# A change to a kernel

A Trainium2 kernel in raw Bass. Each change is traced through the code before it is run; then its result is given, and at the end why.

## The inputs

From the reference program:

~~~python
D_MODEL = 1024
BATCH = 1
SEQ = 512
DEPTH = 1
CONV_WIDTH = 512
CONV_KERNEL = 31
N_HEADS = 8
QK_NOPE_DIM = 64
QK_ROPE_DIM = 32
V_HEAD_DIM = 64
Q_LORA_RANK = 384
KV_LORA_RANK = 256
ROPE_THETA = 10000.0
Q_BLOCK = 128
QK_HEAD_DIM = QK_NOPE_DIM + QK_ROPE_DIM
MLA_WIDTH = N_HEADS * V_HEAD_DIM
D_FF = 2816
FFN_KERNEL = 3
N_BRANCHES = 2
NORM_EPS = 1e-6
IN_SPLITS = (2 * CONV_WIDTH, Q_LORA_RANK, KV_LORA_RANK, QK_ROPE_DIM, N_BRANCHES * D_MODEL)
D_IN = 2 * CONV_WIDTH + Q_LORA_RANK + KV_LORA_RANK + QK_ROPE_DIM + N_BRANCHES * D_MODEL
ATT_HEADS = 8
ATT_HEAD_DIM = 128
KV_LATENT = 256
IDX_HEADS = 8
IDX_DIM = 64
TOPK_MAX = 256
ATT_SCALE = ATT_HEAD_DIM ** -0.5
INDEX_SCALE = (IDX_HEADS ** -0.5) * (IDX_DIM ** -0.5)
DN_HEADS = 8
DN_DK = 128
DN_DV = 128
CONV_WIDTH_2 = 4
CHUNK = 64
N_GROUPS = 4
EXPERTS_PER_GROUP = 8
N_EXPERTS = N_GROUPS * EXPERTS_PER_GROUP
EXPERT_TOPK = 2
EXPERT_FF = 512
MOE_BLOCK = 128
LN_EPS = 1e-5
RMS_EPS = 1e-6
N_IN = sum(COL_SIZES)
def setup_inputs(seed=0):
    out = dict(first_inputs(seed))
    for name, value in second_inputs(seed + 1).items():
        if name != "x":
            out[name + "_2"] = value
    return out
def setup_inputs(seed=0):
    import zlib
    import numpy as np
    out = dict(_drawn_inputs(seed))
    spreads = {}
    factors = {'norm1_g': 4.662,
     'conv_dw_b': 3.056,
     'conv_ln_g': 4.217,
     'conv_ln_b': 4.872,
     'b_conv_out': 3.364,
     'q_norm_g': 8.0,
     'kv_norm_g': 8.0,
     'norm2_g': 3.224,
     'ffn_dw_b': 3.06,
     'b_ada_2': 3.941,
     'kv_norm_g_2': 8.0,
     'dn_norm_g_2': 26.552}
    for name, (base, spread) in spreads.items():
        noise = np.random.default_rng([zlib.crc32(name.encode()), seed]).standard_normal(out[name].shape)
        drawn = base * np.exp(spread * noise) if base else spread * noise
        out[name] = jnp.asarray(drawn.astype(out[name].dtype))
    for name, factor in factors.items():
        out[name] = (out[name] * factor).astype(out[name].dtype)
    return out
~~~

## The kernel

This version passes the check below. Parts that the changes do not touch are left out, as marked.

~~~python
from contextlib import ExitStack
import numpy as np
import concourse.bass as bass
from concourse import mybir
ACT = mybir.ActivationFunctionType
ALU = mybir.AluOpType
AX = mybir.AxisListType
F32 = mybir.dt.float32
I32 = mybir.dt.int32
U32 = mybir.dt.uint32
P = 128
S = 512
TT = S // P
D = 1024
DT = D // P
CW, CK = 512, 31
CT = CW // P
HPAD = CK // 2
H1, NOPE, ROPE, VD = 8, 64, 32, 64
QR, KVR = 384, 256
FF = 2816
FT = FF // P
RING = 4
CHUNK = 32
BANKS = 8
EPS = 1e-6
TWO_PI = 2.0 * np.pi
class Plan:
    def __init__(self):
        self.blocks = []
        self.jobs = []
        self.number = {}
        self.emptied = {}
        self.count = {"act": 0, "dve": 0}
        self.first = {}
        self.last_user = {}
    def weights(self, blocks):
        at = len(self.blocks)
        self.blocks += blocks
        return at
    def align(self, n):
        while len(self.blocks) % CHUNK + n > CHUNK:
            self.blocks.append(None)
# ... lines 44 to 58 left out
def column_blocks(weight, rows, cols):
    return [(weight, k, cols) for k in range(rows // P)]
def span(a, n=P):
    return ("cols", a, n)
def make_plan():
    p = Plan()
    plan_first(p)
    plan_second(p)
    while len(p.blocks) % CHUNK:
        p.blocks.append(None)
    return p
# ... lines 70 to 150 left out
def experts_array(inputs):
    gate, up = inputs["w_gate_2"][0], inputs["w_up_2"][0]
    half = EF // 2
    both = np.concatenate([gate[:, :, :half], up[:, :, :half], gate[:, :, half:], up[:, :, half:]], axis=2)
    out = np.zeros((NE, 3, P, CHUNK * P), np.float32)
    for i, (w, tiles) in enumerate(((both[:, :D // 2], 4), (both[:, D // 2:], 4), (inputs["w_down_2"][0], 4))):
        out[:, i] = w.reshape(NE, tiles, P, -1).transpose(0, 2, 1, 3).reshape(NE, P, -1)
    return out
def stream_array(inputs, plan):
    n = len(plan.blocks) // CHUNK
    out = np.zeros((n, P, CHUNK, P), np.float32)
    for i, b in enumerate(plan.blocks):
        if b is not None:
            out[i // CHUNK, :, i % CHUNK] = block_array(inputs, b)
    return out.reshape(n, P, CHUNK * P)
def columns(a, tiles):
    return a.reshape(tiles, P).T
VECS = {}
def vec_layout():
    at = 0
    for name, n in (("norm1_g", 8), ("conv_dw_w", CT * CK), ("conv_dw_b", CT), ("conv_ln_g", CT),
                    ("conv_ln_b", CT), ("b_conv_out", 8), ("q_norm_g", 3), ("kv_norm_g", 2),
                    ("norm2_g", 8), ("ffn_dw_w", 2 * FT * 3), ("ffn_dw_b", 2 * FT),
                    ("norm_f_g", 8), ("freq", 1), ("phase", 1), ("turn", 1),
                    ("b_ada_2", 48), ("kv_norm_g_2", 2), ("conv_w_2", 24 * 4),
                    ("dn_norm_g_2", 1), ("ln_g_2", 8), ("ln_b_2", 8)):
        VECS[name] = (at, n)
        at += n
    return at
NVEC = vec_layout()
def vec_array(inputs):
    out = np.zeros((P, NVEC), np.float32)
    def put(name, a):
        at, n = VECS[name]
        out[:, at:at + n] = a
    def flat(name):
        return inputs[name].reshape(inputs[name].shape[-1])
# ... lines 188 to 205 left out
class Core:
    def __init__(self, nc, ctx, plan, args):
# ... lines 208 to 210 left out
        self.ps = ctx.enter_context(nc.psum_tensor("banks", [P, BANKS, 512], F32))
# ... lines 212 to 216 left out
        self.arena = self.sb("arena", [P, ARENA])
# ... lines 218 to 221 left out
        rows = nc.dram_tensor("expert_rows", [NB * SLOTS, D], F32, kind="Internal").ap()
        results = nc.dram_tensor("expert_results", [NB * SLOTS, D], F32, kind="Internal").ap()
        self.x_spill = nc.dram_tensor("first_result", [P, TT, D], F32, kind="Internal").ap()
        self.mod_rows = nc.dram_tensor("modulation_rows", [6, D], F32, kind="Internal").ap()
        self.y_spill = nc.dram_tensor("attention_result", [P, DT, S], F32, kind="Internal").ap()
# ... lines 227 to 229 left out
    def sb(self, name, shape, dt=F32):
        return self.ctx.enter_context(self.nc.sbuf_tensor(name, shape, dt))
    def sem(self, name):
        if name not in self.sems:
            self.sems[name] = self.ctx.enter_context(self.nc.semaphore(name))
        return self.sems[name]
    def vec(self, name, i=0):
        at = VECS[name][0] + i
        return self.vecs[:, at:at + 1]
    def view(self, at, *shape):
        n = int(np.prod(shape))
        assert at + n <= ARENA, (at, n)
        v = self.arena[:, at:at + n]
        if len(shape) == 2:
            return v.rearrange("p (a b) -> p a b", a=shape[0])
        if len(shape) == 3:
            return v.rearrange("p (a b c) -> p a b c", a=shape[0], b=shape[1])
        return v
    def bank(self, name, i):
        return self.ps[:, self.plan.number[name, i] % BANKS, :]
    def reused(self, name, i):
        return self.plan.number[name, i] >= BANKS
    def bank_free(self, name, i):
        return self.put_away(*self.plan.jobs[self.plan.number[name, i] - BANKS][:2])
    def finished(self, name, i):
        return self.sem("job_done"), self.plan.number[name, i] + 1
    def put_away(self, name, i):
        who, value = self.plan.emptied[name, i]
        return self.sem("emptied_" + who), value
    def landed(self, at):
        n = at // CHUNK
        return self.sem(f"weights{n % RING}"), 16 * (n // RING + 1)
    def weight(self, at, n=1):
        o = at % CHUNK * P
        return self.ring[:, at // CHUNK % RING, o:o + n * P]
    def emptied(self, who, name, i):
        self.given[who] += 1
        assert self.plan.emptied[name, i] == (who, self.given[who]), (name, i, who)
        return self.sem("emptied_" + who)
ARENA = 34936 + 64
X_, H_, BIG_ = 0, 4096, 8192
U_ = BIG_ + FT * S
CV_ = U_ + CT * (S + CK - 1)
C_ = CV_ + CT * S
SQ_ = C_ + 3072
RS_ = SQ_ + 4 * S
TAB_ = RS_ + S
TMP_ = TAB_ + S
O_ = TMP_ + 6 * S
SM_ = O_ + 2048
def load_weights(c, sp):
    for n in range(len(c.plan.blocks) // CHUNK):
        if n >= RING:
            sp.wait_ge(c.sem("job_done"), c.plan.last_user[n - RING] + 1)
        sp.dma_start(c.ring[:, n % RING, :], c.args["stream"][n]).then_inc(c.sem(f"weights{n % RING}"), 16)
# ... lines 285 to 294 left out
    def gemm(name, i, rhs, tiles, ready=None):
        if c.reused(name, i):
            pe.wait_ge(*c.bank_free(name, i))
        bank, at = c.bank(name, i), c.plan.first[name, i]
        for k in range(tiles):
            if k == 0 or (at + k) % CHUNK == 0:
                pe.wait_ge(*c.landed(at + k))
            if ready:
                pe.wait_ge(c.sem(ready), k + 1)
            m = pe.matmul(bank, c.weight(at + k), rhs(k), start=k == 0, stop=k == tiles - 1)
        m.then_inc(c.sem("job_done"), 1)
    def column_sum(name, k, tiles):
        if k == 0 and c.reused(name, 0):
            pe.wait_ge(*c.bank_free(name, 0))
        squares[0] += 1
        pe.wait_ge(c.sem("squares"), squares[0])
        m = pe.matmul(c.bank(name, 0), c.ones[:, :], sq[:, k % 4, :], start=k == 0, stop=k == tiles - 1)
        m.then_inc(c.sem("job_done") if k == tiles - 1 else sq_used, 1)
    def column_sums(name, tiles):
        for k in range(tiles):
            column_sum(name, k, tiles)
# ... lines 316 to 418 left out
    def squares(source, tiles, before=lambda k: None, tables=False):
        for k in range(tiles):
            if tables and k == tiles - 1:
                a.activation(nmax[:, 3:4], eps, ACT.Sqrt)
            before(k)
            if k >= 4:
                used[0] += 1
                a.wait_ge(c.sem("squares_used"), used[0])
            a.activation(sq[:, k % 4, :], source(k), ACT.Square).then_inc(c.sem("squares"), 1)
        used[0] += tiles - 1 - max(tiles - 4, 0)
    def root(name, width, out=None):
        a.wait_ge(*c.finished(name, 0))
        bank = c.bank(name, 0)
        a.activation(rstd if out is None else out, bank, ACT.Sqrt, bias=eps, scale=1.0 / width) \
            .then_inc(c.emptied("act", name, 0), 1)
# ... lines 434 to 556 left out
    def rows_times_root(out, source, gain, tiles, name, root):
        for k in range(tiles):
            v.scalar_tensor_tensor(out[:, k, :], source[:, k, :], c.vec(gain, k), root, ALU.mult, ALU.mult) \
                .then_inc(c.sem(name), 1)
# ... lines 561 to 607 left out
    def rotate(bank, out, scale):
        v.scalar_tensor_tensor(out[64:96], bank[64:96], scale, tab[64:96], ALU.mult, ALU.mult)
        m = v.scalar_tensor_tensor(tmp[64:96, 5, :], bank[96:P], scale, tab[96:P], ALU.mult, ALU.mult)
        return m
# ... lines 612 to 726 left out
def first_pool(c, g):
    kT, kr = c.view(BIG_ + 4096, H1, S), c.view(C_ + 5 * S, S)
    g.wait_ge(c.sem("kr_turned"), 1)
    for h in range(H1):
        g.tensor_copy(kT[64:96, h, :], kr[64:96]).then_inc(c.sem("kr_spread"), 1)
HA, AD = 8, 128
CKV = 256
IH, ID = 8, 64
TOPK = 128
ATT_SCALE = AD ** -0.5
INDEX_SCALE = IH ** -0.5 * ID ** -0.5
DH = 8
NE, NG, EG, EF = 32, 4, 8, 512
SLOTS = 64
OVER = 16
NB = NE + OVER
ALPHA = 2.0 ** 0.25
LN_EPS = 1e-5
SET_ASIDE = -1e30
FUTURE = -1e38
TAKEN = -3e38
C_QA = 0
C_CK = C_QA + HA * AD
C_QI = C_CK + CKV
C_KI = C_QI + IH * ID
C_WI = C_KI + ID
C_DN = C_WI + IH
C_A = C_DN + 3 * D
C_B = C_A + DH
C_Z = C_B + DH
C_G = C_Z + D
DC_ORDER = tuple(range(8, 16)) + tuple(range(8)) + tuple(range(16, 24))
BLK = 32
def decays_at(i):
    return {10: (0, 2), 11: (4, 6), 12: (1, 3), 13: (5, 7)}.get(i, ())
def queries_at(i):
    return {13: (0, 2), 14: (4, 6), 16: (1, 3), 17: (5, 7)}.get(i, ())
def turns_x(i):
    return i % 4 == 2 and i < HA * TT
def place(b):
    return b // 2 + 4 * (b % 2)
# ... lines 768 to 814 left out
    def merge_32(pair):
        for b in pair:
            p.job("P0", b, "dve")
        for b in pair:
            p.job("vt", b, "dve")
    def merge_32_done(pair):
        for b in pair:
            p.job("Y0", b, "act")
            p.job("X0", b, "dve")
    def merge_64(pair):
        for b in pair:
            p.job("P1", b, "dve")
        for b in pair:
            p.job("Y1", b, "act")
# ... lines 829 to 873 left out
QI_, KI_, CK_, MADD_ = B0, B0 + 2048, B0 + 2560, B0 + 3584
QA_, KH_, VH_ = B0 + 5632, B0 + 9728, B0 + 13824
Y_, YT_, PB_ = B0 + 17920, B0 + 19968, B0 + 24064
RS2_ = PB_ + 2048
Q_, K_, V_, BA_ = B0, B0 + 4096, B0 + 8192, B0 + 12288
QE_, ST_, MSK_ = BA_ + 8192, BA_ + 9216, BA_ + 10240
M_, QK_, W_ = X_, BA_, BA_ + 4096
# ... lines 881 to 884 left out
TP_ = MSK_
MASK_32, MASK_64, TRI, TRI_STRICT = 5, 6, 7, 8
GATE1_, GS_, BS_ = QE_, ST_, MSK_
AG_, AB_ = H_ + 2 * D, H_ + 3 * D
LN_S, MV_S, ROOT_S, RSTD_S = 0, 48, 56, 60
# ... lines 890 to 892 left out
SQ_S, SK_S, RK_S, BK_S, BV_S, SO_S = WI_S, ARAW_S, TMP_S, TMP2_S, NALOG_S, DTB_S
SMALL = 576
def squares_view(c, i):
    return c.view((W_ + 1024, W_ + 1536, QE_, QE_ + 512)[i % 4], S)
def decay_view(c, b):
    return c.view(V_ + 512 * place(b), S)
def tokens(small, at):
    return small[:, at:at + 32].rearrange("p (t h) -> p t h", t=TT)
def sums(c, pe, name, tiles, source, counted, squares, used=True):
    pe.wait_ge(*c.bank_free(name[0], name[1]))
    bank = c.bank(name[0], name[1])
    for k in range(tiles):
        squares[0] += 1
        pe.wait_ge(c.sem(counted), squares[0])
        m = pe.matmul(bank, c.ones[:, :], source(k), start=k == 0, stop=k == tiles - 1)
        m.then_inc(c.sem("job_done") if k == tiles - 1 else c.sem("squares2_used"), 1)
# ... lines 909 to 917 left out
    def gemm(name, i, rhs, tiles, ready=None):
        if c.reused(name, i):
            pe.wait_ge(*c.bank_free(name, i))
        bank, at = c.bank(name, i), c.plan.first[name, i]
        for k in range(tiles):
            if k == 0 or (at + k) % CHUNK == 0:
                pe.wait_ge(*c.landed(at + k))
            if ready:
                pe.wait_ge(c.sem(ready), k + 1)
            m = pe.matmul(bank, c.weight(at + k), rhs(k), start=k == 0, stop=k == tiles - 1)
        m.then_inc(c.sem("job_done"), 1)
# ... lines 929 to 1018 left out
    def heads(b):
        return range(4 * (b % 2), 4 * (b % 2) + 4)
    def each(name, b, f):
        pe.wait_ge(*c.bank_free(name, b))
        bank = c.bank(name, b)
        for j, hd in enumerate(heads(b)):
            m = f(bank[:, j * P:(j + 1) * P], j, hd)
        m.then_inc(done, 1)
    def mm(out, lhsT, rhs, start=True, stop=True):
        return pe.matmul(out, lhsT, rhs, start=start, stop=stop)
    def ts(b):
        return slice(b // 2 * P, b // 2 * P + P)
    def pairs(at, b):
        return c.view(at + 512 * (b % 2), 4, P)
    def solved(at, b):
        return c.view(at + 512 * b, 4, P)
# ... lines 1035 to 1062 left out
    def merge_32(pair):
        for b in pair:
            pe.wait_ge(c.sem("unit"), 2 * TT)
            pe.wait_ge(c.sem("expanded"), b + 1)
            each("P0", b, lambda o, j, hd: mm(o, solved(M_, b)[:, j, :], pairs(Y0_, b)[:, j, :]))
        for b in pair:
            pe.wait_ge(c.sem("qkv_silu"), 16 + 4 * (b % 2) + 4)
            each("vt", b, lambda o, j, hd: pe.transpose(o, v_[:, hd, ts(b)], c.ident[:, :]))
    def merge_32_done(pair):
        for b in pair:
            pe.wait_ge(*c.put_away("P0", b))
            each("Y0", b, lambda o, j, hd: mm(o, pairs(X0_, b)[:, j, :], pairs(PP_, b)[:, j, :]))
            each("X0", b, lambda o, j, hd: mm(o, pairs(PP_, b)[:, j, :], pairs(X0_, b)[:, j, :]))
    def merge_64(pair):
        for b in pair:
            pe.wait_ge(*c.put_away("Y0", b))
            each("P1", b, lambda o, j, hd: mm(o, solved(M_, b)[:, j, :], pairs(Y1_, b)[:, j, :]))
        for b in pair:
            pe.wait_ge(*c.put_away("X0", b))
            pe.wait_ge(*c.put_away("P1", b))
            each("Y1", b, lambda o, j, hd: mm(o, pairs(X1_, b)[:, j, :], pairs(PP_, b)[:, j, :]))
# ... lines 1084 to 1107 left out
            def out(o, j, hd):
                mm(o, q[:, hd, ts(b)], st[:, hd, :], stop=False)
                return mm(o, solved(QK_, b)[:, j, :], v_[:, hd, ts(b)], start=False)
# ... lines 1111 to 1130 left out
    def out_gemm(i):
        t, f = i // 2, i % 2
        pe.wait_ge(*c.bank_free("wo2", i))
        bank, at = c.bank("wo2", i), c.plan.first["wo2", i]
        for k in range(DT):
            if DT * k % CHUNK == 0:
                pe.wait_ge(*c.landed(at + DT * k))
            m = pe.matmul(bank, mg[:, k, t * P:(t + 1) * P], c.weight(at + DT * k + 4 * f, 4),
                          start=k == 0, stop=k == DT - 1)
        m.then_inc(done, 1)
    def turn_h3(t):
        for f in range(2):
            pe.wait_ge(*c.bank_free("ht", 2 * t + f))
            bank = c.bank("ht", 2 * t + f)
            pe.wait_ge(c.sem("h3"), 2 * t + f + 1)
            for g_ in range(4):
                k = 4 * f + g_
                m = pe.transpose(bank[:, g_ * P:(g_ + 1) * P], htok[:, t, k * P:(k + 1) * P], c.ident[:, :])
            m.then_inc(done, 1)
    def router(t):
        pe.wait_ge(*c.bank_free("rt", t))
        bank, turned = c.bank("rt", t), h3_turned(c, t)
        pe.wait_ge(c.sem("route_weights"), 16)
        for k in range(DT):
            if k % 4 == 0:
                pe.wait_ge(*c.put_away("ht", 2 * t + k // 4))
            m = pe.matmul(bank[:, 0:36], turned[:, k, :], c.route_w[:, k, :], start=k == 0, stop=k == DT - 1)
        m.then_inc(done, 1)
# ... lines 1159 to 1178 left out
def h3_turned(c, t):
    return c.view(H_ + t % 2 * D, DT, P)
# ... lines 1181 to 1188 left out
    sem = c.sem
    def put(name, i, out, func=ACT.Copy, cols=512, **kw):
        a.wait_ge(*c.finished(name, i))
        bank = c.bank(name, i)
        a.activation(out, bank[:, 0:cols], func, **kw).then_inc(c.emptied("act", name, i), 1)
# ... lines 1194 to 1259 left out
    def pairs(at, b):
        return c.view(at + 512 * (b % 2), S)
    def decay_exps(b):
        upper, lower = c.view(QK_ + 512 * b, S), c.view(A5_ + 512 * (place(b) % 2), S)
        a.wait_ge(c.sem("decays"), place(b) + 1)
        put("gb", b, decay_view(c, b), ACT.Exp)
        a.activation(upper, upper, ACT.Exp)
        a.activation(lower, lower, ACT.Exp, scale=-1.0).then_inc(sem("decay_exps"), 1)
    def compact(b):
        m = c.view(M_ + 512 * b, 4, P)
        out = c.view(AC_, BLK, 32).rearrange("p s h -> p h s")
        a.wait_ge(c.sem("unit"), place(b) + 1)
        for r in range(0, P, BLK):
            last = a.activation(out[r:r + BLK, 4 * b:4 * b + 4, :], m[r:r + BLK, :, r:r + BLK], ACT.Copy)
        last.then_inc(sem("compacted"), 1)
    def expand(b):
        a.wait_ge(c.sem("inverse"), 1)
        if b >= 2:
            a.wait_ge(*c.finished("X0", b - 2))
        for at, of in ((Y0_, YC_), (X0_, XC_)):
            out = c.view(at + 512 * (b % 2), 4, P)
            blocks = c.view(of, BLK, 32).rearrange("p s h -> p h s")
            for r in range(0, P, BLK):
                last = a.activation(out[r:r + BLK, :, r:r + BLK], blocks[r:r + BLK, 4 * b:4 * b + 4, :], ACT.Copy)
        last.then_inc(sem("expanded"), 1)
# ... lines 1285 to 1323 left out
    def merge_32_done(pair):
        for b in pair:
            put("Y0", b, pairs(Y1_, b))
    def merge_64(pair):
        for b in pair:
            put("Y1", b, pairs(Y1_, b))
# ... lines 1330 to 1374 left out
    def root(t):
        a.wait_ge(c.sem("var_known"), t + 1)
        a.activation(sm[:, ROOT_S + t:ROOT_S + t + 1], sm[:, MV_S + 2 * t + 1:MV_S + 2 * t + 2], ACT.Sqrt,
                     bias=c.cons[:, 1:2]).then_inc(sem("rooted"), 1)
    def put_h3(i):
        put("ht", i, c.view(H_ + i // 2 % 2 * D + i % 2 * 512, 512))
# ... lines 1381 to 1400 left out
    sm, sem = c.small, c.sem
# ... lines 1402 to 1488 left out
    def per_head(table, b):
        g0 = 4 * (b % 2)
        return tokens(sm, table)[:, b // 2, g0:g0 + 4].unsqueeze(2).to_broadcast([P, 4, P])
    def per_token(table, b, j):
        at = table + 8 * (b // 2) + 4 * (b % 2) + j
        return sm[:, at:at + 1]
    def wide(bank):
        return bank.rearrange("p (j q) -> p j q", j=4)
    def pairs(at, b):
        return c.view(at + 512 * (b % 2), 4, P)
    def part(rows, b):
        g0 = 4 * (b % 2)
        return rows[:, g0:g0 + 4, b // 2 * P:b // 2 * P + P]
    def decays(b):
        v.wait_ge(*c.finished("gb", b))
        bank = c.bank("gb", b)
        upper, lower = c.view(QK_ + 512 * b, 4, P), pairs(A5_, place(b))
        v.tensor_tensor(upper, wide(bank), per_head(CUM_S, b), ALU.subtract)
        v.drain()
        v.tensor_scalar(lower, upper, 0.0, None, ALU.max)
        v.drain()
        v.tensor_scalar(upper, upper, 0.0, None, ALU.min).then_inc(sem("decays"), 1)
    def key_products(b):
        v.wait_ge(c.sem("decay_masked"), 2 * place(b) + 1)
        v.wait_ge(*c.finished("kk", b))
        bank = c.bank("kk", b)
        for j in range(4):
            m = v.scalar_tensor_tensor(c.view(M_ + 512 * b, 4, P)[:, j, :], bank[:, j * P:(j + 1) * P],
                                       per_token(BK_S, b, j), pairs(A5_, place(b))[:, j, :], ALU.mult, ALU.mult)
        m.then_inc(c.emptied("dve", "kk", b), 1)
    def query_products(b):
        v.wait_ge(c.sem("decay_masked"), 2 * place(b) + 2)
        v.wait_ge(*c.finished("qk", b))
        bank = c.bank("qk", b)
        upper = c.view(QK_ + 512 * b, 4, P)
        v.tensor_tensor(upper, wide(bank), upper, ALU.mult).then_inc(c.emptied("dve", "qk", b), 1)
        v.wait_ge(*c.put_away("gb", b))
        v.tensor_tensor(part(q, b), part(q, b), decay_view(c, b).rearrange("p (j q) -> p j q", j=4), ALU.mult) \
            .then_inc(sem("q_decayed"), 1)
# ... lines 1528 to 1594 left out
    def mask(i):
        return masks[:, i, :].unsqueeze(1).to_broadcast([P, 4, P])
    def merge_32(pair):
        for b in pair:
            v.wait_ge(*c.finished("P0", b))
            bank = c.bank("P0", b)
            v.tensor_tensor(pairs(PP_, b), wide(bank), mask(MASK_32), ALU.mult).then_inc(c.emptied("dve", "P0", b), 1)
        for b in pair:
            v.wait_ge(*c.finished("vt", b))
            bank = c.bank("vt", b)
            v.tensor_tensor(part(v_, b), wide(bank), per_head(BV_S, b), ALU.mult).then_inc(c.emptied("dve", "vt", b), 1)
    def merge_32_done(pair):
        for b in pair:
            v.wait_ge(*c.finished("X0", b))
            bank = c.bank("X0", b)
            v.tensor_copy(pairs(X1_, b), wide(bank)).then_inc(c.emptied("dve", "X0", b), 1)
    def merge_64(pair):
        for b in pair:
            v.wait_ge(*c.finished("P1", b))
            bank = c.bank("P1", b)
            v.tensor_tensor(pairs(PP_, b), wide(bank), mask(MASK_64), ALU.mult).then_inc(c.emptied("dve", "P1", b), 1)
# ... lines 1616 to 1710 left out
def residual(c, v, t):
    z = c.view(XTOK_, TT, D)[:, t, :]
    if t == 0:
        v.wait_ge(c.sem("residual_rows"), 32)
    v.scalar_tensor_tensor(z, z, c.small[:, MV_S + 2 * t:MV_S + 2 * t + 1], c.view(AG_, D), ALU.subtract, ALU.mult)
    v.drain()
    v.scalar_tensor_tensor(z, z, c.small[:, RSTD_S + t:RSTD_S + t + 1], c.view(AB_, D), ALU.mult, ALU.add) \
        .then_inc(c.sem("residual"), 1)
# ... lines 1719 to 1771 left out
    def unit(b):
        m = c.view(M_ + 512 * b, 4, P)
        g.wait_ge(*c.put_away("kk", b))
        g.affine_select(out=m, in_=m, compare_op=ALU.not_equal, fill=1.0, base=0, pattern=[[0, 4], [-1, P]],
                        channel_multiplier=1).then_inc(c.sem("unit"), 1)
# ... lines 1777 to 1791 left out
    for side in range(2):
# ... lines 1793 to 1801 left out
ADA_ = U_
MOD_TILES = 6 * D // P
# ... lines 1804 to 1835 left out
def modulation_act(c, a):
    row = c.view(ADA_, D)
    a.wait_ge(c.sem("condition_in"), 16)
    a.activation(row, row, ACT.Silu).then_inc(c.sem("condition"), 1)
def modulation_pool(c, g):
    g.dma_start(c.view(ADA_, D), c.args["c"].to_broadcast([P, D])).then_inc(c.sem("condition_in"), 16)
    for i in range(MOD_TILES):
        if i >= 4:
            g.wait_ge(c.sem("ada_used"), i - 3)
        g.dma_start(c.view(ADA_ + (2 + i % 4) * D, D), c.args["w_adaT"][i]).then_inc(c.sem(f"ada{i % 4}"), 16)
XTOK_, HTOK_ = BA_, Q_
RT_ = MSK_ + 9 * P
RT_LG, RT_EXP, RT_SEL = 0, 144, 164
RT_OH1, RT_OH2, RT_OHG, RT_ING, RT_O1, RT_O2, RT_T, RT_DESC, RT_THR, RT_BLK = \
    452, 580, 708, 724, 756, 788, 820, 1332, 1340, 1348
RT_NB, RT_END, RT_POS, RT_S, RT_BE, RT_HOME, RT_AWAY, RT_X = 1364, 1396, 1428, 1556, 1588, 1608, 1640, 1672
ROUTE = RT_X + OVER * NE
GATE_S, DEST_S, BLK_S = 484, 492, 500
LASTG_S = 264
SLOT_S, HERE_S, FAR_S = 64, 128, 256
FAR = 4096.0
APART = -1024.0
def route_dve(c, v):
    r = c.route
    def T(at, *shape):
        n = int(np.prod(shape))
        s = r[:, at:at + n]
        if len(shape) == 2:
            return s.rearrange("p (a b) -> p a b", a=shape[0])
        if len(shape) == 3:
            return s.rearrange("p (a b c) -> p a b c", a=shape[0], b=shape[1])
        return s
    def tt(out, a, b, op):
        v.tensor_tensor(out, a, b, op)
        v.drain()
    def red(out, a, op):
        v.tensor_reduce(out, a, AX.X, op)
        v.drain()
    def over(a, n):
        return a.unsqueeze(2).to_broadcast([P, TT, n])
    def first_max(out, values, n, top):
        desc = T(RT_DESC, 8)[:, 8 - n:8].unsqueeze(1).to_broadcast([P, TT, n])
        t, m = T(RT_T, TT, n), T(RT_S, TT)
        red(top, values, ALU.max)
        tt(t, values, over(top, n), ALU.is_equal)
        tt(t, t, desc, ALU.mult)
        red(m, t, ALU.max)
        tt(out, t, over(m, n), ALU.is_equal)
# ... lines 1884 to 1936 left out
    v.tensor_copy(c.small[:, FAR_S:FAR_S + 8].bitcast(I32), far).then_inc(c.sem("destinations"), 1)
    v.drain()
    v.wait_ge(c.sem("route_exps"), 1)
    gates = c.small[:, GATE_S:GATE_S + 8].rearrange("p (k t) -> p k t", k=2)
    zg, den = T(RT_S + 16, TT), T(RT_S + 20, TT)
    red(zg, T(RT_EXP, TT, NG), ALU.add)
    v.tensor_scalar(den, ex[:, 16:20], 1.0, None, ALU.add)
    v.drain()
    tt(den, den, zg, ALU.mult)
    v.reciprocal(gates[:, 0, :], den)
    v.drain()
    tt(gates[:, 1, :], gates[:, 0, :], ex[:, 16:20], ALU.mult)
    last = c.small[:, LASTG_S:LASTG_S + TT * LAST].rearrange("p (t e) -> p t e", t=TT)
    for k, at in enumerate((RT_OH1, RT_OH2)):
        tt(T(RT_X + 64 * k, TT, LAST), T(at, TT, NE)[:, :, NE - LAST:],
           gates[:, k, :].unsqueeze(2).to_broadcast([P, TT, LAST]), ALU.mult)
    tt(last, T(RT_X, TT, LAST), T(RT_X + 64, TT, LAST), ALU.add)
    be = T(RT_BE, OVER + 1)
    x = r[0:1, RT_X:RT_X + OVER * NE].rearrange("p (a b) -> p a b", a=OVER)
    tt(x, end[0:1].unsqueeze(1).to_broadcast([1, OVER, NE]),
       T(RT_BLK, OVER)[0:1].unsqueeze(2).to_broadcast([1, OVER, NE]), ALU.is_le)
    red(be[0:1, 0:OVER], x, ALU.add)
    v.tensor_scalar(be[0:1, 0:OVER], be[0:1, 0:OVER], float(NE - 1), None, ALU.min)
    v.tensor_copy(be[0:1, OVER:OVER + 1], end[0:1, NE - 1:NE])
    v.drain()
    v.tensor_copy(c.small[0:1, BLK_S:BLK_S + OVER + 1].bitcast(I32), be[0:1]).then_inc(c.sem("blocks"), 1)
    residual(c, v, TT - 1)
def pair_slots(c, p):
    here = c.small[:, HERE_S:HERE_S + TT * NE].rearrange("p (t e) -> p t e", t=TT)[:, :, 2 * p:2 * p + 2]
    slot = c.small[:, SLOT_S:SLOT_S + SLOTS].unsqueeze(1).unsqueeze(1)
    return (c.view(XS_, TT, 2, SLOTS), slot.to_broadcast([P, TT, 2, SLOTS]),
            here.unsqueeze(3).to_broadcast([P, TT, 2, SLOTS]))
def slots_of_pair(c, v, p):
    if p:
        v.wait_ge(c.sem("gathered"), 2 * p)
    v.tensor_tensor(*pair_slots(c, p), ALU.is_equal).then_inc(c.sem("slots"), 1)
def route_counts(c, g):
    r = c.route
    g.iota(r[:, RT_DESC:RT_DESC + 8], pattern=[[-1, 8]], base=8, channel_multiplier=0, allow_small_or_imprecise_dtypes=True)
    g.iota(r[:, RT_THR:RT_THR + 7], pattern=[[SLOTS, 7]], base=SLOTS, channel_multiplier=0,
           allow_small_or_imprecise_dtypes=True)
    g.iota(r[:, RT_HOME:RT_HOME + NE], pattern=[[SLOTS, NE]], base=0, channel_multiplier=0,
           allow_small_or_imprecise_dtypes=True)
    g.iota(r[:, RT_AWAY:RT_AWAY + NE], pattern=[[-SLOTS, NE]], base=SLOTS * (NE - 1), channel_multiplier=0,
           allow_small_or_imprecise_dtypes=True)
    g.iota(c.small[:, SLOT_S:SLOT_S + SLOTS], pattern=[[1, SLOTS]], base=int(APART), channel_multiplier=0,
           allow_small_or_imprecise_dtypes=True)
    g.memset(r[:, RT_SEL + 128:RT_SEL + 160], 0.0)
    g.iota(r[:, RT_BLK:RT_BLK + OVER], pattern=[[1, OVER]], base=0, channel_multiplier=0,
           allow_small_or_imprecise_dtypes=True)
    g.drain()
    g.memset(c.cons[:, 3:4], 0.0).then_inc(c.sem("counts"), 1)
def route_pool(c, g):
    g.wait_ge(c.sem("destinations"), 1)
    g.wait_ge(c.sem("zeroed"), 32)
    htok = c.view(HTOK_, TT, D)
    for k in range(2):
        for t in range(TT):
            i = FAR_S + 4 * k + t
            g.indirect_dma_start(
                out=c.xs_rows, out_offset=bass.IndirectOffsetOnAxis(ap=c.small[:, i:i + 1].bitcast(U32), axis=0),
                in_=htok[:, t, :], in_offset=None, bounds_check=NB * SLOTS - 1, oob_is_err=False) \
                .then_inc(c.sem("scattered"), 16)
HALF = EF // 2
XS_ = QE_
XST_ = XS_ + 512
HB_ = XST_ + 4 * 512
assert HB_ + 2 * HALF <= MSK_ + 8 * P
SG_ = RT_
HT_ = SG_ + 2 * HALF
YO_ = HT_ + 2 * HALF
GR_ = YO_ + 3 * 512
MID = NE // 2
LAST = 2
GT_, GSEL_ = Q_ + 2 * D, Q_ + 3 * D
OVER_TURNED, OVER_HIDDEN, OVER_OUT = 2, 1, MID % 3
TOGETHER = 4
GU_BANK, Y_BANK, T_BANK, H_BANK = 0, 2, 4, 6
assert GR_ + 512 <= ARENA
def expert_place(c, n, part):
    i = 3 * (n % 3) + part
    if i < RING:
        return c.ring[:, (len(c.plan.blocks) // CHUNK + i) % RING, :]
    return c.view((X_, BA_ + 4096, K_, V_, H_)[i - RING], CHUNK * P)
def expert_products(c, pe, n, b, xsT, landed, last, turned=None, half=None):
    out = c.ps[:, GU_BANK + b, :]
    for part in range(2):
        w = expert_place(c, n, part).rearrange("p (k h n) -> p k h n", k=4, h=2)
        if turned:
            pe.wait_ge(*turned(part))
        pe.wait_ge(*landed(part))
        for k in range(4):
            d = 4 * part + k
            row = xsT[:, d % 4, d // 4 * SLOTS:(d // 4 + 1) * SLOTS]
            for side in range(2):
                m = pe.matmul(out[side * SLOTS:(side + 1) * SLOTS], row, w[:, k, side, :], start=d == 0, stop=d == DT - 1)
        if part == 0 and half:
            m.then_inc(half, 1)
    m.then_inc(last, 1)
def expert_down(c, pe, n, b, hT, last):
    out = c.ps[:, Y_BANK + b, :]
    w = expert_place(c, n, 2).rearrange("p (f h n) -> p f h n", f=4, h=2)
    for f in range(4):
        row = hT[:, f % 2, f // 2 * SLOTS:(f // 2 + 1) * SLOTS]
        for side in range(2):
            m = pe.matmul(out[side * SLOTS:(side + 1) * SLOTS], row, w[:, f, side, :], start=f == 0, stop=f == 3)
    m.then_inc(last, 1)
def expert_turn(c, pe, source, bank, n, last):
    for k in range(n):
        m = pe.transpose(c.ps[:, bank, k * P:(k + 1) * P], source[:, k * P:(k + 1) * P], c.ident[:, :])
    m.then_inc(last, 1)
def over_rows(c):
    return c.view(XS_, 512)
def turned_view(c, b):
    return c.view(XST_ + b * 512, 4, P)
def hidden_view(c, b):
    return c.view(HB_ + b * HALF, HALF)
def hidden_turned_view(c, b):
    return c.view(HT_ + b * HALF, 2, P)
def over_count(c, engine):
    engine.wait_ge(c.sem("blocks"), 1)
    return engine.value_load(c.small[0:1, BLK_S + OVER:BLK_S + OVER + 1].bitcast(I32), min_val=0, max_val=OVER)
def over_blocks(engine, used, body):
    with engine.Fori(0, OVER // TOGETHER) as i:
        with engine.If(i * TOGETHER < used):
            for j in range(TOGETHER):
                body(i * TOGETHER + j)
def slot_rows(blocks, n):
    return blocks[n].rearrange("s (h n) -> h s n", h=2)
def experts_sp(c, sp):
    chunks = len(c.plan.blocks) // CHUNK
    def load(n, part):
        sp.dma_start(expert_place(c, n, part), c.args["experts"][n, part]).then_inc(c.sem(f"expert{part}_{n % 3}"), 16)
    sp.wait_ge(*c.finished("P1", 2 * TT - 1))
    load(1, 1)
    for i in range(2):
        sp.wait_ge(c.sem("job_done"), c.plan.last_user[chunks - 4 + i] + 1)
        load(0, i)
    sp.wait_ge(*c.finished("ba", DT - 1))
    load(2, 0)
    sp.wait_ge(*c.put_away("bd", DT - 1))
    load(1, 2)
    sp.wait_ge(*c.finished("wo2", 2 * TT - 1))
    load(0, 2)
    load(1, 0)
    load(2, 1)
    sp.wait_ge(*c.finished("rt", TT - 1))
    sp.wait_ge(c.sem("residual"), TT)
    load(2, 2)
    def body(i):
        e = sp.value_load(c.small[0:1, bass.ds(i + BLK_S, 1)].bitcast(I32), min_val=0, max_val=NE - 1)
        sp.wait_ge(c.sem("over_free"), i + 1)
        sp.wait_ge(c.sem("down_done"), MID)
        sp.wait_ge(c.sem("gathered"), MID + 2)
        sp.wait_ge(c.sem("slots"), MID // 2 + 2)
        sp.wait_ge(c.sem("scattered"), 16 * 2 * TT)
        for part in range(3):
            sp.dma_start(expert_place(c, MID - 1, part),
                         c.args["experts"][bass.ds(e, 1), part].rearrange("a p n -> (a p) n")) \
                .then_inc(c.sem("over_weights"), 16)
        for side in range(2):
            sp.dma_start(over_rows(c)[side * SLOTS:(side + 1) * SLOTS],
                         c.xs_blocks[bass.ds(i + NE, 1)].rearrange("a s (h n) -> h (a s) n", h=2)[side]) \
                .then_inc(c.sem("over_weights"), 16)
    for n in range(3, NE):
        if n == MID + 2:
            over_blocks(sp, over_count(c, sp), body)
            sp.wait_ge(c.sem("over_done"), 1)
        sp.wait_ge(c.sem("half_done"), n - 2)
        load(n, 0)
        sp.wait_ge(c.sem("gate_up_done"), n - 2)
        load(n, 1)
        sp.wait_ge(c.sem("down_done"), n - 2)
        load(n, 2)
def experts_pe(c, pe):
    def gather(p, side):
        slots, htok = c.view(XS_, TT, P), c.view(HTOK_, TT, D)
        pe.wait_ge(c.sem("slots"), p + 1)
        if p:
            pe.wait_ge(c.sem("rows_copied"), 4 * (p - 1) + 2 * side + 2)
        for k in range(4):
            d = 4 * side + k
            for t in range(TT):
                m = pe.matmul(c.ps[:, T_BANK + side, k * P:(k + 1) * P], htok[:, t, d * P:(d + 1) * P], slots[:, t, :],
                              start=t == 0, stop=t == TT - 1)
        m.then_inc(c.sem("gathered"), 1)
    def turn_last():
        pe.wait_ge(c.sem("slots"), NE // 2 + LAST)
        for e in range(LAST):
            slots = c.view(GSEL_ + 512 * e, TT, P)
            for t in range(TT):
                m = pe.transpose(c.ps[:, T_BANK + e, t * P:(t + 1) * P], slots[:, t, :], c.ident[:, :])
            m.then_inc(c.sem("turned"), 1)
    def add_sum(t):
        pe.wait_ge(c.sem("early_sums"), t + 1)
        for side in range(2):
            pe.matmul(c.ps[:, SUM_BANK[t] + side, :], c.ident[:, :], c.view(Z_ + t * D, 2, 512)[:, side, :],
                      start=True, stop=False)
    def add_last(t):
        for side in range(2):
            pe.wait_ge(c.sem("output_read"), NE - 1 + side)
            m = pe.matmul(c.ps[:, SUM_BANK[t] + side, :], c.view(GT_ + 512 * side, 512)[:, t * P:(t + 1) * P],
                          c.view(YO_ + 512 * side, 512), start=False, stop=True)
        m.then_inc(c.sem("down_done"), 1)
    def down(n):
        pe.wait_ge(c.sem(f"expert2_{n % 3}"), 16 * (n // 3 + 1))
        pe.wait_ge(c.sem("hidden_copied"), n + 1)
        if n >= 2:
            pe.wait_ge(c.sem("output_read"), n - 1)
        expert_down(c, pe, n, n % 2, hidden_turned_view(c, n % 2), c.sem("down_done"))
    def body(i):
        pe.wait_ge(c.sem("over_weights"), 80 * i + 80)
        pe.wait_ge(c.sem("rows_copied"), 2 * MID + 2)
        expert_turn(c, pe, over_rows(c), T_BANK, 4, c.sem("over_turned"))
        pe.wait_ge(c.sem("over_turned_copied"), i + 1)
        pe.wait_ge(c.sem("hidden"), MID + 1)
        expert_products(c, pe, MID - 1, 0, turned_view(c, OVER_TURNED), lambda part: (c.sem("over_weights"), 80 * i + 80),
                        c.sem("over_gate_up"))
        pe.wait_ge(c.sem("over_hidden"), i + 1)
        pe.wait_ge(c.sem("hidden_copied"), MID - 1)
        expert_turn(c, pe, hidden_view(c, OVER_HIDDEN), H_BANK, 2, c.sem("over_hidden_turned"))
        pe.wait_ge(c.sem("over_hidden_copied"), i + 1)
        pe.wait_ge(c.sem("output_read"), MID - 1)
        expert_down(c, pe, MID - 1, 0, hidden_turned_view(c, 0), c.sem("over_down"))
        pe.wait_ge(c.sem("over_output"), i + 1)
    for side in range(2):
        gather(0, side)
    pe.wait_ge(*c.put_away("rank", 0))
    used = over_count(c, pe)
    for n in range(NE):
        if n >= 2:
            pe.wait_ge(c.sem("hidden"), n - 1)
        expert_products(c, pe, n, n % 2, turned_view(c, n % 4),
                        lambda part: (c.sem(f"expert{part}_{n % 3}"), 16 * (n // 3 + 1)), c.sem("gate_up_done"),
                        lambda part: (c.sem("rows_copied"), 4 * (n // 2) + 2 * part + n % 2 + 1), c.sem("half_done"))
        if n:
            down(n - 1)
        if n == MID:
            over_blocks(pe, used, body)
        if n == NE - 1:
            turn_last()
        if n + 2 < NE:
            gather(n // 2 + 1, n % 2)
        pe.wait_ge(c.sem("hidden"), n + 1)
        if n >= 2:
            pe.wait_ge(c.sem("hidden_copied"), n - 1)
        expert_turn(c, pe, hidden_view(c, n % 2), H_BANK + n % 2, 2, c.sem("hidden_turned"))
    pe.wait_ge(c.sem("turned_copied"), LAST)
    add_sum(0)
    down(NE - 1)
    add_sum(1)
    add_last(0)
    add_last(1)
    for t in range(2, TT):
        add_sum(t)
        add_last(t)
def experts_act(c, a):
    def rows(p, side):
        a.wait_ge(c.sem("gathered"), 2 * p + side + 1)
        if p >= 2:
            a.wait_ge(c.sem("gate_up_done"), 2 * p - 2)
        bank = c.ps[:, T_BANK + side, :].rearrange("p (k e s) -> p k e s", k=4, e=2)
        for e in range(2):
            a.activation(turned_view(c, (2 * p + e) % 4)[:, :, side * SLOTS:(side + 1) * SLOTS], bank[:, :, e, :],
                         ACT.Copy).then_inc(c.sem("rows_copied"), 1)
    def body(i):
        a.wait_ge(c.sem("over_turned"), i + 1)
        a.activation(c.view(XST_ + OVER_TURNED * 512, 512), c.ps[:, T_BANK, :], ACT.Copy) \
            .then_inc(c.sem("over_turned_copied"), 1)
        a.wait_ge(c.sem("over_gate_up"), i + 1)
        a.wait_ge(c.sem("hidden"), MID + 1)
        a.activation(c.view(SG_, HALF), c.ps[:, GU_BANK, 0:HALF], ACT.Silu).then_inc(c.sem("over_silu"), 1)
    for side in range(2):
        rows(0, side)
    used = over_count(c, a)
    for n in range(NE):
        a.wait_ge(c.sem("gate_up_done"), n + 1)
        if n >= 2:
            a.wait_ge(c.sem("hidden"), n - 1)
        a.activation(c.view(SG_ + n % 2 * HALF, HALF), c.ps[:, GU_BANK + n % 2, 0:HALF], ACT.Silu) \
            .then_inc(c.sem("silu"), 1)
        if n == MID:
            over_blocks(a, used, body)
        if n + 2 < NE:
            rows(n // 2 + 1, n % 2)
    for e in range(LAST):
        a.wait_ge(c.sem("turned"), e + 1)
        a.activation(c.view(GT_ + 512 * e, 512), c.ps[:, T_BANK + e, :], ACT.Copy).then_inc(c.sem("turned_copied"), 1)
def experts_dve(c, v):
    def body(i):
        v.wait_ge(c.sem("over_silu"), i + 1)
        v.wait_ge(c.sem("hidden_turned"), MID)
        v.tensor_tensor(hidden_view(c, OVER_HIDDEN), c.view(SG_, HALF), c.ps[:, GU_BANK, HALF:EF], ALU.mult) \
            .then_inc(c.sem("over_hidden"), 1)
        v.wait_ge(c.sem("over_hidden_turned"), i + 1)
        v.wait_ge(c.sem("down_done"), MID - 1)
        v.tensor_copy(c.view(HT_, HALF), c.ps[:, H_BANK, 0:HALF]).then_inc(c.sem("over_hidden_copied"), 1)
        v.tensor_tensor(*pair_slots(c, MID // 2 + 1), ALU.is_equal)
        v.drain()
        v.wait_ge(c.sem("over_down"), i + 1)
        v.wait_ge(c.sem(f"stored_rows{OVER_OUT}"), 32 * len(range(OVER_OUT, MID, 3)))
        v.wait_ge(c.sem("output_free"), i + 1)
        v.tensor_tensor(c.view(YO_ + OVER_OUT * 512, 512), c.ps[:, Y_BANK, :], c.view(GR_, 512), ALU.mult) \
            .then_inc(c.sem("over_output"), 1)
    v.wait_ge(c.sem("gate_row"), 32)
    used = over_count(c, v)
    slots_of_pair(c, v, 1)
    for n in range(NE):
        if n and n % 2 == 0 and n + 2 < NE:
            slots_of_pair(c, v, n // 2 + 1)
        v.wait_ge(c.sem("silu"), n + 1)
        if n >= 2:
            v.wait_ge(c.sem("hidden_turned"), n - 1)
        v.tensor_tensor(hidden_view(c, n % 2), c.view(SG_ + n % 2 * HALF, HALF), c.ps[:, GU_BANK + n % 2, HALF:EF],
                        ALU.mult).then_inc(c.sem("hidden"), 1)
        if n == NE - 1:
            output_last(c, v, n - 1)
        elif n:
            output(c, v, n - 1)
        if n == MID:
            over_blocks(v, used, body)
        v.wait_ge(c.sem("hidden_turned"), n + 1)
        if n >= 2:
            v.wait_ge(c.sem("down_done"), n - 1)
        v.tensor_copy(c.view(HT_ + n % 2 * HALF, HALF), c.ps[:, H_BANK + n % 2, 0:HALF]) \
            .then_inc(c.sem("hidden_copied"), 1)
        if n == NE - LAST:
            last_slots(c, v)
    early_sum(c, v, 0)
    output_last(c, v, NE - 1)
    for t in range(1, TT):
        early_sum(c, v, t)
def last_slots(c, v):
    here = c.small[:, HERE_S:HERE_S + TT * NE].rearrange("p (t e) -> p t e", t=TT)
    gate = c.small[:, LASTG_S:LASTG_S + TT * LAST].rearrange("p (t e) -> p t e", t=TT)
    slot = c.small[:, SLOT_S:SLOT_S + SLOTS].unsqueeze(1).to_broadcast([P, TT, SLOTS])
    v.wait_ge(c.sem("gathered"), NE)
    for side in range(2):
        for e in range(LAST):
            n = NE - LAST + e
            out = c.view(GSEL_ + 512 * side, TT, 2, SLOTS)[:, :, 1 - side if e == 0 else side, :]
            v.tensor_tensor(out, slot, here[:, :, n:n + 1].to_broadcast([P, TT, SLOTS]), ALU.is_equal)
            v.drain()
            m = v.tensor_tensor(out, out, gate[:, :, e:e + 1].to_broadcast([P, TT, SLOTS]), ALU.mult)
        m.then_inc(c.sem("slots"), 1)
def output_last(c, v, n):
    v.wait_ge(c.sem("down_done"), n + 1)
    for side in range(2):
        if n == NE - LAST:
            v.wait_ge(c.sem(f"stored_rows{side}"), 32 * len(range(side, NE - LAST, 3)))
        r = slice(side * SLOTS, (side + 1) * SLOTS)
        m = slice((1 - side) * SLOTS, (2 - side) * SLOTS) if n == NE - LAST else r
        o = v.tensor_tensor(c.view(YO_ + 512 * side, 512)[m], c.ps[r, Y_BANK + n % 2, :], c.view(GR_, 512)[r], ALU.mult)
        if n == NE - 1 or side == 1:
            o.then_inc(c.sem("output_read"), 1)
def early_sum(c, v, t):
    gates = c.small[:, GATE_S:GATE_S + 8].rearrange("p (k t) -> p k t", k=2)
    z = c.view(Z_ + t * D, D)
    v.wait_ge(c.sem(f"gathered{t}"), 16)
    v.scalar_tensor_tensor(z, c.view(Y0_ROWS + t * D, D), gates[:, 0, t:t + 1], c.view(XTOK_, TT, D)[:, t, :],
                           ALU.mult, ALU.add)
    v.drain()
    v.wait_ge(c.sem(f"gathered{4 + t}"), 16)
    v.scalar_tensor_tensor(z, c.view(Y1_ROWS + t * D, D), gates[:, 1, t:t + 1], z, ALU.mult, ALU.add) \
        .then_inc(c.sem("early_sums"), 1)
def output(c, v, n):
    v.wait_ge(c.sem("down_done"), n + 1)
    if n >= 3:
        v.wait_ge(c.sem(f"stored_rows{n % 3}"), 32 * (n // 3))
    if n == MID:
        v.wait_ge(c.sem("over_done"), 1)
    v.tensor_tensor(c.view(YO_ + n % 3 * 512, 512), c.ps[:, Y_BANK + n % 2, :], c.view(GR_, 512), ALU.mult) \
        .then_inc(c.sem("output_read"), 1)
def experts_pool(c, g):
    def body(i):
        g.wait_ge(c.sem("over_output"), i + 1)
        g.sem_inc(c.sem("over_free"), 1)
        for side in range(2):
            g.dma_start(c.y_blocks[bass.ds(i + NE, 1)].rearrange("a s (h n) -> h (a s) n", h=2)[side],
                        c.view(YO_ + OVER_OUT * 512, 512)[side * SLOTS:(side + 1) * SLOTS]).then_inc(c.sem("over_stored"), 16)
        g.wait_ge(c.sem("over_stored"), 32 * i + 32)
        g.sem_inc(c.sem("output_free"), 1)
    for n in range(NE):
        if n == MID:
            g.sem_inc(c.sem("output_free"), 1)
            g.sem_inc(c.sem("over_free"), 1)
            over_blocks(g, over_count(c, g), body)
            g.sem_inc(c.sem("over_done"), 1)
        if n >= NE - LAST:
            break
        g.wait_ge(c.sem("output_read"), n + 1)
        for side in range(2):
            g.dma_start(slot_rows(c.y_blocks, n)[side],
                        c.view(YO_ + n % 3 * 512, 512)[side * SLOTS:(side + 1) * SLOTS]) \
                .then_inc(c.sem(f"stored_rows{n % 3}"), 16)
    for j in range(3):
        g.wait_ge(c.sem(f"stored_rows{j}"), 32 * len(range(j, NE - LAST, 3)))
LNG_, LNB_ = Q_, Q_ + D
Y0_ROWS, Y1_ROWS, Z_ = K_, H_, V_
FIN_S = 556
SUM_BANK = (T_BANK, GU_BANK, H_BANK, Y_BANK)
def sum_bank(c, t):
    return c.ps[:, SUM_BANK[t]:SUM_BANK[t] + 2, :].rearrange("p a b -> p (a b)")
def final_act(c, a):
    fin = c.small[:, FIN_S:FIN_S + 20]
    a.activation(fin[:, 8:9], c.cons[:, 1:2], ACT.Sqrt)
    for t in range(TT):
        z = c.view(Z_ + t * D, D)
        a.wait_ge(c.sem("early_sums"), t + 1)
        a.wait_ge(c.sem("down_done"), NE + t + 1)
        a.activation(z, sum_bank(c, t), ACT.Copy, accum_out=fin[:, 12 + t:13 + t])
        a.drain()
        a.activation(fin[:, t:t + 1], fin[:, 12 + t:13 + t], ACT.Copy, scale=-1.0 / D).then_inc(c.sem("mean_known"), 1)
        a.drain()
        a.activation(c.view(Y0_ROWS + t * D, D), z, ACT.Square, bias=fin[:, t:t + 1], accum_out=fin[:, 4 + t:5 + t])
        a.drain()
        a.activation(fin[:, 8 + t:9 + t], fin[:, 4 + t:5 + t], ACT.Sqrt, bias=c.cons[:, 1:2], scale=1.0 / D) \
            .then_inc(c.sem("last_root"), 1)
def final_dve(c, v):
    fin = c.small[:, FIN_S:FIN_S + 20]
    lng, lnb = c.view(LNG_, D), c.view(LNB_, D)
    v.wait_ge(c.sem("norm_rows"), 32)
    for t in range(TT):
        y1, z = c.view(Y1_ROWS + t * D, D), c.view(Z_ + t * D, D)
        v.wait_ge(c.sem("mean_known"), t + 1)
        v.scalar_tensor_tensor(y1, z, fin[:, t:t + 1], lng, ALU.add, ALU.mult)
        v.wait_ge(c.sem("last_root"), t + 1)
        v.reciprocal(fin[:, 16 + t:17 + t], fin[:, 8 + t:9 + t])
        v.drain()
        v.scalar_tensor_tensor(z, y1, fin[:, 16 + t:17 + t], lnb, ALU.mult, ALU.add).then_inc(c.sem("finished"), 1)
def final_pool(c, g):
    for t in range(TT):
        for k, at in enumerate((Y0_ROWS, Y1_ROWS)):
            i = DEST_S + 4 * k + t
            g.indirect_dma_start(
                out=c.view(at + t * D, D), out_offset=None, in_=c.y_rows,
                in_offset=bass.IndirectOffsetOnAxis(ap=c.small[:, i:i + 1].bitcast(U32), axis=0)) \
                .then_inc(c.sem(f"gathered{4 * k + t}"), 16)
def final_sp(c, sp):
    sp.wait_ge(c.sem("gathered"), NE)
    for at, name in ((LNG_, "ln_g_row"), (LNB_, "ln_b_row")):
        sp.dma_start(c.view(at, D), c.args[name].to_broadcast([P, D])).then_inc(c.sem("norm_rows"), 16)
    for t in range(TT):
        sp.wait_ge(c.sem("finished"), t + 1)
        sp.dma_start(c.args["out"][t * P:(t + 1) * P, :], c.view(Z_ + t * D, D)).then_inc(c.sem("stored"), 16)
    sp.wait_ge(c.sem("stored"), 16 * TT)
def constants_pool(c, g):
    g.memset(c.cons[:, 0:1], EPS)
    g.memset(c.view(U_, CT * (S + CK - 1)), 0.0).then_inc(c.sem("pads"), 1)
    g.memset(c.ones[:, :], 1.0).then_inc(c.sem("constants"), 1)
    g.drain()
    g.affine_select(out=c.ident[:, :], in_=c.ones[:, :], compare_op=ALU.is_equal, fill=0.0, base=0,
                    pattern=[[-1, P]], channel_multiplier=1).then_inc(c.sem("constants"), 1)
def program(nc, plan, args):
# ... lines 2391 to 2394 left out
        def _(pe):
            first_pe(c, pe)
            second_pe(c, pe)
            experts_pe(c, pe)
        @block.scalar
        def _(act):
            first_act(c, act)
            second_act(c, act)
            experts_act(c, act)
            final_act(c, act)
        @block.vector
        def _(dve):
            first_dve(c, dve)
            dve.drain()
            second_dve(c, dve)
            route_dve(c, dve)
            experts_dve(c, dve)
            final_dve(c, dve)
        @block.gpsimd
        def _(pool):
            constants_pool(c, pool)
            first_pool(c, pool)
            pool.wait_ge(*c.put_away("mo", DT - 1))
            modulation_pool(c, pool)
            second_pool(c, pool)
            route_pool(c, pool)
            experts_pool(c, pool)
            final_pool(c, pool)
# ... lines 2423 to 2437 left out
def kernel(**inputs):
# ... lines 2439 to 2443 left out
    arrays = {
# ... lines 2445 to 2450 left out
        "a_log": np.tile(inputs["a_log_2"], (1, TT)),
        "dt_bias": np.tile(inputs["dt_bias_2"], (1, TT)),
# ... lines 2453 to 2460 left out
    args = {k: nc.dram_tensor("in_" + k, a.shape, mybir.dt.from_np(a.dtype), kind="ExternalInput").ap()
            for k, a in arrays.items()}
    args["out"] = nc.dram_tensor("out_0", (S, D), F32, kind="ExternalOutput").ap()
# ... lines 2464 to 2467 left out
~~~

## The check

Each version is built for the chip and then run in the instruction-level simulator with its race detector on. The run must end, and the outputs must be finite and agree with the reference within bounds. A version can fail by a data race, a semaphore race, a deadlock, NaN or inf, wrong values, a read of memory that it has not written, or a refusal by the build. The simulator fills memory that was never written with NaN and refuses most reads of bytes that still belong to an earlier tile.

## Change 1, to the kernel above

~~~diff
--- before.py
+++ after.py
@@ -2182,12 +2182,8 @@
             pe.wait_ge(c.sem("hidden_copied"), n - 1)
         expert_turn(c, pe, hidden_view(c, n % 2), H_BANK + n % 2, 2, c.sem("hidden_turned"))
     pe.wait_ge(c.sem("turned_copied"), LAST)
-    add_sum(0)
     down(NE - 1)
-    add_sum(1)
-    add_last(0)
-    add_last(1)
-    for t in range(2, TT):
+    for t in range(TT):
         add_sum(t)
         add_last(t)
 def experts_act(c, a):
~~~

### Trace

1. The single hunk, at the tail of `experts_pe`. Before: `add_sum(0)`, `down(NE - 1)`, `add_sum(1)`, `add_last(0)`, `add_last(1)`, then pairs for t = 2, 3. After: `down(NE - 1)`, then `add_sum(t)`, `add_last(t)` for t = 0..3. Touched are PSUM banks `SUM_BANK = (4, 0, 6, 2)` with their neighbours, bank 3 for `down(31)`, the buffers `Z_`, `GT_`, `YO_`, and the semaphores `early_sums`, `output_read`, `down_done`.

2. `down(31)` moved ahead of `add_sum(0)`. It waits for `expert2_1`, `hidden_copied` >= 32 and `output_read` >= 30. VectorE gives `hidden_copied` 32 at the end of its loop trip n = 31, with no need of anything from `add_sum`. Deadlock through this move? VectorE next runs `early_sum(0)`, which waits for `gathered0` and `gathered4`; these come from `final_pool` after the stores of n <= 29. None of that waits on the moved PE instructions, so no cycle forms.

3. Banks for `add_sum(0)` are 4 and 5. Their readers are the ScalarE copies of `turned`, and `pe.wait_ge(c.sem("turned_copied"), LAST)` still stands before everything. `add_sum(1)` writes banks 0 and 1, whose last VectorE reads are the `hidden` products; `hidden` >= 32 was waited for before the last `expert_turn`. These banks are clean.

4. Values of `output_read`, counted by hand. In `experts_dve`, `elif n: output(c, v, n - 1)` runs for n = 1..30, so `output(0)` to `output(29)`: 30 increments. At n = 31, `output_last(30)` increments only where `side == 1`: value 31. After the loop, `output_last(31)` increments on both sides: 32 after side 0, 33 after side 1. The overflow bodies never increment this semaphore. The wait in `down(31)` for 30 agrees: `output(29)` was the last reader of bank 3.

5. What `add_last(t)` waits for: `pe.wait_ge(c.sem("output_read"), NE - 1 + side)`, that is 31 for side 0 and 32 for side 1. It then reads all 128 partitions of `c.view(YO_ + 512 * side, 512)` as the moving operand.

6. Who writes those bytes? For n = 30, side 0 goes to `m = slice(64, 128)` of `YO_`, and side 1 to partitions 0:64 of `YO_ + 512`. For n = 31, side 0 goes to partitions 0:64 of `YO_`, and side 1 to 64:128 of `YO_ + 512`. The side 0 matmul therefore needs value 32, and the side 1 matmul needs 33. The waits give 31 and 32, one short each.

7. Then what covered the passing version? Its first `add_last` came after `add_sum(1)`, which waits for `early_sums` >= 2. VectorE issues `early_sum(0)`, then `output_last(c, v, NE - 1)`, then `early_sum(1)`. The second increment of `early_sums` sits behind both writes of `output_last(31)` on the same queue, with a `v.drain()` between. So `YO_` was complete by then; the order came from that wait, not from `output_read`.

8. The new order at t = 0: `add_sum(0)` needs `early_sums` >= 1, which `early_sum(0)` gives before `output_last(31)` begins. `add_last(0)` side 0 then asks for 31, already reached by `output_last(30)`. Does any other line hold PE back? `down(31)` only increments `down_done` to 32, releasing VectorE into `output_last(31)`; PE does not wait for the result. Thus the PE read of `YO_` partitions 0:64 and the VectorE write there have no ordering. On side 1, value 32 comes from the side 0 write, while partitions 64:128 of `YO_ + 512` are still being written.

9. What would be read? Partitions 0:64 of `YO_` hold rows of `output(27)`, since 27 % 3 = 0: finite and written, so stale sums rather than NaN. From t = 1 on, `early_sums` >= 2 restores the order; only token tile 0 is exposed.

10. Remaining places. `add_sum(2)` writes banks 6 and 7 after `early_sums` >= 3, and the last copy out of 7 precedes that. `add_sum(3)` writes banks 2 and 3 after `early_sums` >= 4, behind the reads of `output_last(31)`. `down_done` still reaches 33 to 36 in token order, as `final_act` expects, and all its increments are by PE, whose matmuls complete in program order according to the Trainium skill's page "TensorE: Matmul & The Clock Gate".

11. Weighing: deadlock and bank conflicts closed. The unordered pair in step 8 exists on every schedule, because no semaphore joins the two accesses. The race detector should meet it before stale values reach the comparison. The forecast is a data race on `YO_` between `add_last(0)` and `output_last(31)`, with wrong values for token tile 0 as the consequence behind it.

Verdict before the run: it fails with a data race (chance of passing: 3 in 100).

### Result

The version failed with a data race.

~~~text
RaceCondition: Single-core race (core 0)
READ(arena) without proper synchronization with prior op WRITE(arena) which is DVE instruction #1446, but this READ is only synchronized with DVE instructions through #1445.
Prior Instruction I-11253 : DVE TensorTensor wait:S[down_done]>=32 out=[dt.float32@arena_set+32896:[[35000, 64], [1, 512]]] in=[dt.float32@banks_set+1536:[[4096, 64], [1, 512]], dt.float32@arena_set+34432:[[35000, 64], [1, 512]]] op=AluOpType.mult  update:S[output_read]++1
Current Instruction I-6408 :  PE Matmult wait:S[output_read]>=31 out=[dt.float32@banks_set+2048:[[4096, 128], [1, 512]]] in=[dt.float32@arena_set+32896:[[35000, 128], [1, 512]], dt.float32@arena_set+10240:[[35000, 128], [1, 128]]] start_tensor_calc=False stop_tensor_calc=True tile_size=(128, 128) tile_position=(0, 0) 
~~~

## Trying a fix

Steps 6 and 8 found it: the PE read at arena 32896 (`YO_`), into bank 4, waits for `output_read` >= 31, while the DVE write by `output_last(31)` raises it to 32. A repair can ask for 32 and 33; `NE + side` names both writes directly.

~~~diff
--- before.py
+++ after.py
@@ -2135,5 +2135,5 @@
     def add_last(t):
         for side in range(2):
-            pe.wait_ge(c.sem("output_read"), NE - 1 + side)
+            pe.wait_ge(c.sem("output_read"), NE + side)
             m = pe.matmul(c.ps[:, SUM_BANK[t] + side, :], c.view(GT_ + 512 * side, 512)[:, t * P:(t + 1) * P],
                           c.view(YO_ + 512 * side, 512), start=False, stop=True)
~~~

Each side's read of `YO_` now follows its last write, for every t. The new risk is a count never reached: 30 from `output`, one from `output_last(30)` and two from `output_last(31)` make exactly 33. `output_last(31)` needs only `down_done` 32, already issued by `down(NE - 1)`, so no cycle forms. The increments of `down_done` past 32 come after that wait, and the bank orders of step 10 still hold. A second hidden fault seems unlikely. Chance of passing: 95 in 100.

The patched version passed the check.

The run confirms that 32 and 33 are reached and that `add_last` at every t passes the race detector; the patched version was not run on a chip. The patch cures the fault: each side now waits for the last write it reads and for nothing later. The simpler tail loop stays whole. The only overlap given up is the unsafe one, and the printed code shows no other place to mend.

## Why change 1 failed

The code decides the case: a wait for a count covers only what was ordered before the increments that it counts, and 31 stops short of the write of `output_last(31)`. Before the change the guard was just as short, but `add_sum(1)` stood ahead of the first `add_last` and its wait covered the write.

On a chip the engines synchronize only through semaphores, as the Trainium skill's architecture page says, so the matmul may take the older rows of `output(27)`. That harm was not run.

The trace in hindsight. The forecast of a data race was right, and steps 6 to 8 decided it. The message confirms side 0 of step 8. It does not name the side 1 pair, though the patched version raises that wait too. The passing run supports the closing of the deadlock in step 2 and of the bank reuse in steps 3 and 10. The stale rows of step 9 were not observed in any run.

To carry over. When a change pulls a consumer ahead of an unrelated wait, check that a wait still ahead of the consumer covers the last write it reads, because the wait left behind may have been the only thing ordering that write.
